# A change to a kernel

A Trainium2 kernel in Tile for eight cores. Each change is traced through the code before it is run; then its result is given, and at the end why.

## The inputs

From the reference program:

~~~python
D_MODEL = 1024
BATCH = 1
SEQ = 1024
DEPTH = 1
HEAD_DIM = 64
N_Q_HEADS = 8
N_KV_HEADS = 2
Q_PER_KV = N_Q_HEADS // N_KV_HEADS
ATTN_WIDTH = N_Q_HEADS * HEAD_DIM
KV_WIDTH = N_KV_HEADS * HEAD_DIM
WINDOW = 128
BLOCK = 128
N_BUCKETS = 32
MAX_DISTANCE = 128
SSM_HEAD_DIM = 64
SSM_HEADS = 8
SSM_GROUPS = 2
HEADS_PER_GROUP = SSM_HEADS // SSM_GROUPS
SSM_WIDTH = SSM_HEADS * SSM_HEAD_DIM
D_STATE = 128
CONV_K = 4
CHUNK = 128
XBC_WIDTH = SSM_WIDTH + 2 * SSM_GROUPS * D_STATE
MIX_WIDTH = ATTN_WIDTH + SSM_WIDTH
IN_WIDTH = ATTN_WIDTH + 2 * KV_WIDTH + SSM_WIDTH + XBC_WIDTH + SSM_HEADS
D_FF = -(-8 * D_MODEL // (3 * 256)) * 256
EPS = 1e-6
kernel_name = "hymba_swa_sink_ssd_adaln_block"
_first_inputs = setup_float32
_narrow_inputs = setup_float32
~~~

The reference program's inputs, by name, type and shape, before any split over the cores:

~~~text
x: bfloat16 [1, 1024, 1024]
c: bfloat16 [1, 1024]
ada_w: bfloat16 [1, 1024, 6144]
ada_b: bfloat16 [1, 6144]
norm1: bfloat16 [1, 1024]
w_in: bfloat16 [1, 1024, 2312]
conv_w: bfloat16 [1, 4, 1024]
conv_b: bfloat16 [1, 1024]
dt_bias: bfloat16 [1, 8]
A_log: bfloat16 [1, 8]
D_skip: bfloat16 [1, 8]
sinks: bfloat16 [1, 8]
attn_out_norm: bfloat16 [1, 512]
ssm_out_norm: bfloat16 [1, 512]
w_o: bfloat16 [1, 1024, 1024]
norm2: bfloat16 [1, 1024]
w_gate_up: bfloat16 [1, 1024, 5632]
w_down: bfloat16 [1, 2816, 1024]
rel_bias: bfloat16 [32, 8]
final_norm: bfloat16 [1024]
~~~

## The kernel

This version passes the check below. Parts that the changes do not touch are left out, as marked.

~~~python
from contextlib import ExitStack
import ml_dtypes
import numpy as np
from concourse import bass, mybir
from concourse.libnrt import (
    TRN2_NUM_CORES_PER_NODE as NODE,
    PhysicalAddress,
    get_dma_mask_from_physical,
    logical_to_physical_core_id,
)
I32 = mybir.dt.int32
BF, F16, F32 = mybir.dt.bfloat16, mybir.dt.float16, mybir.dt.float32
F = mybir.ActivationFunctionType
A = mybir.AluOpType
AX = mybir.AxisListType.X
EPS = 1e-6
NEG = -1.0e30
ALL8 = ("core_a", "core_b", "hbm")
def input_shard_spec():
    return {
        "c": (None, ALL8),
        "ada_w": (None, ALL8, None),
# ... lines 23 to 31 left out
def _bucket(dist):
    n = np.maximum(dist, 0)
    large = 16 + (np.log(np.maximum(n, 1) / 16) / np.log(128 / 16) * 16).astype(np.int32)
    return np.where(n < 16, n, np.minimum(large, 31)).astype(np.int32)
# ... lines 36 to 50 left out
    flags = np.zeros((8, 128, 16), np.float32)
# ... lines 52 to 60 left out
        flags[r] = row
# ... lines 62 to 65 left out
def _phys(lg, n4):
    return logical_to_physical_core_id(lg, n4, trn_type="TRN2")
# ... lines 68 to 73 left out
        def route(rank, base=base, n4=n4, me=me):
            to = _phys(base + rank, n4)
            pa = PhysicalAddress.from_phys(to)
            return dict(pid=pa.pnc, routing_id=pa.rid, dma_engine_mask=get_dma_mask_from_physical(me, to))
        def incoming(rank, base=base, n4=n4, me=me):
            return bin(get_dma_mask_from_physical(_phys(base + rank, n4), me)).count("1")
        yield r, route, incoming
def kernel(tc, ins, outs):
    nc = tc.nc
    V, S, G, T = nc.vector, nc.scalar, nc.gpsimd, nc.tensor
# ... lines 84 to 89 left out
    ins = {k: v[:] for k, v in ins.items()}
    EXPLN, TANH = "natural_log_exp_and_others", "exp_and_others"
    ET = mybir.EngineType
    es = ExitStack()
    with es:
        cp = es.enter_context(tc.sbuf_pool(name="cp", bufs=1))
        wk = es.enter_context(tc.sbuf_pool(name="wk", bufs=2))
        pp = es.enter_context(tc.psum_pool(name="pp", bufs=8))
        dp = es.enter_context(tc.tile_pool(name="dp", bufs=1, space=bass.MemoryType.DRAM))
        def ps(shape, dt=F32, name="ps"):
            return pp.tile(shape, dt, name=name, tag="b")
        def ct(shape, dt, name, tag=None):
            return cp.tile(shape, dt, name=name, tag=tag or name)
        def after(a, *bs):
            for b in bs:
                tc.add_manual_dep(
                    a.ins,
                    b.ins.name,
                    mybir.DependencyInfo(mybir.DependencyClass.Sync, mybir.DependencyReason.DATA),
                    reason="order",
                )
# ... lines 111 to 140 left out
        nc.scalar.dma_start(out=relb[0:32, :], in_=ins["rel_bias"])
        def ld(dst, src, depth=2, gate=None):
            d = nc.sync.dma_start(out=dst, in_=src)
            if len(queue) >= depth:
                after(d, queue[-depth])
            if gate is not None:
                after(d, gate)
            queue.append(d)
# ... lines 149 to 166 left out
        cbx = ins["conv_b"][0, bass.ds(gpar * 256, 256)].rearrange("(u f) -> u f", u=2)
        cbb = ins["conv_b"][0].rearrange("(s f) -> s f", f=256)[2:4, bass.ds(gpar * 128, 128)]
        G.dma_start(out=prB[16:18, :], in_=cbx)
        G.dma_start(out=prB[18:20, :], in_=cbb)
# ... lines 171 to 173 left out
        slow = mats[:, 384:512]
        kz = ct([128, 2, 384], F16, "kz")
        V.memset(kz[:], 0.0)
        eps = ct([128, 1], F32, "eps")
        V.memset(eps[:], EPS)
        ones1 = ct([1, 128], BF, "ones1")
        V.memset(ones1[:], 1.0)
        ones16 = ct([128, 256], F16, "ones16")
        V.memset(ones16[:], 1.0)
        nhalf = ct([128, 4], F32, "nhalf")
        G.memset(nhalf[:], -0.5)
        onesf = ct([128, 128], F32, "onesf")
        V.memset(onesf[:], 1.0)
        def rstd(dst, ms):
            n = ms.shape[-1]
            l = wk.tile([128, 4], F32, name="lnr")
            S.activation(l[:, 0:n], ms, F.Ln, bias=eps[:])
            S.activation(dst, l[:, 0:n], F.Exp, scale=-0.5)
        def rsq(dst, ms):
            G.tensor_tensor(dst, ms, nhalf[:, 0 : ms.shape[-1]], A.pow)
        def sum_eps(dst, src, wgt, scale=1.0):
            j_ = wk.tile([128, 256], BF, name="sj")
            V.tensor_tensor_reduce(j_[:, 0 : src.shape[-1]], src, wgt, scale, EPS, A.mult, A.add, dst)
        ce = ct([128, 1], F32, "ce")
        cond = ct([128, 1], F16, "cond")
        S.activation(ce[:], c_in[:], F.Exp, scale=-1.0)
        hrow = ct([1, 16], BF, "hrow")
        hnames = ("dt_bias", "A_log", "D_skip", "sinks")
        for n in range(2):
            nc.scalar.dma_start(out=hrow[:, 4 * n : 4 * n + 4], in_=ins[hnames[n]])
        V.tensor_scalar(ce[:], ce[:], 1.0, None, A.add)
        V.reciprocal(ce[:], ce[:])
        V.tensor_tensor(cond[:], ce[:], c_in[:], A.mult)
        kzf = kz[:].rearrange("p e f -> p (e f)")
        def warm(*ns):
            p_ = ps([128, 512], name="warm")
            for n in ns:
                T.matmul(p_[:, 0:n], kzf[:, 0:128], kzf[:, 0:n], start=True, stop=True)
        warm(512, 512, 512)
        pm = ps([128, 16], name="pm")
        for j in range(16):
            T.matmul(pm[:, j : j + 1], ada[:, j * 128 : j * 128 + 128], cond[:], start=True, stop=True)
        pf = ps([4, 384], name="pf")
        T.matmul(pf[:], relb[:], oh[:], start=True, stop=True)
        warm(512, 512, 512, 512)
        prC = ct([12, 128], BF, "prC")
# ... lines 220 to 225 left out
        fdr = dp.tile([4, 384], BF, name="fdr")
        sq = ct([128, 1024], BF, "sq")
        sqv = ct([128, 1024], BF, "sqv", "diag")
        ss = ct([128, 4], F32, "ss")
        rs = ct([128, 3], F32, "rs")
        def square_v(dst, src, acc):
            V.tensor_tensor_reduce(dst, src, src, 1.0 / 1024, 0.0, A.mult, A.add, acc)
        square_v(sqv[:], xt[:, 2, :], ss[:, 2:3])
        V.tensor_copy(fb[:], pf[:])
        G.dma_start(out=fdr[:], in_=fb[:])
        id16 = ct([128, 128], F16, "id16")
        G.tensor_copy(id16[:], ident)
        bias = ct([128, 4, 256], BF, "bias")
        fd = fdr[:]
        win_ap = bass.AP(tensor=fd.tensor, offset=fd.offset + 1, ap=[[1, 128], [384, 4], [1, 256]])
        win = ins["w_in"][0].rearrange("(k p) c -> p k c", p=128)
        wx = ct([128, 8, 512], BF, "wx")
        wq = ct([128, 8, 384], BF, "wq")
        wv = ct([128, 8, 64], BF, "wv")
        wz = ct([128, 8, 260], BF, "wz")
        ld(wx[:, :, 0:256], win[:, :, bass.ds(par * 256 + 1280, 256)], 8, gate=m1_ready)
        flags = ct([128, 16], F32, "flags")
        nc.sync.dma_start(out=flags[:], in_=flags_d[bass.ds(pid, 1), :, :].rearrange("o p f -> (o p) f"))
        ld(wz[:, :, 256:260], win[:, :, bass.ds(par * 4 + 2304, 4)], 8)
        ld(wx[:, :, 256:384], win[:, :, bass.ds(par * 128 + 1792, 128)], 8)
        for n in range(2, 4):
            nc.sync.dma_start(out=hrow[:, 4 * n : 4 * n + 4], in_=ins[hnames[n]])
        ld(mats[:, 128:512], mats_d[:, 128:512], 4)
        ld(wq[:, :, 0:256], win[:, :, bass.ds(par * 256, 256)], 4)
        ld(wq[:, :, 256:320], win[:, :, bass.ds(par * 64 + 512, 64)], 4)
        ld(bias[:], win_ap, 4)
        ld(wx[:, :, 384:512], win[:, :, bass.ds(par * 128 + 2048, 128)], 3)
        ld(ada[:, 2048:4096], ins["ada_w"][0, :, 2048:4096], 3)
        ld(ada[:, 4096:6144], ins["ada_w"][0, :, 4096:6144], 3)
        ld(wv[:], win[:, :, bass.ds(par * 64 + 640, 64)], 3)
        blk = ct([8, 2, 512], BF, "blk")
        wo = ct([128, 4, 1024], BF, "wo")
        wov = ins["w_o"][0]
        def load_mid(gate):
            ld(wz[:, :, 0:256], win[:, :, bass.ds(par * 256 + 768, 256)], 3, gate=gate)
            nc.sync.dma_start(out=prC[0:2, :], in_=row(ins["attn_out_norm"], 2))
            nc.sync.dma_start(out=prC[2:4, :], in_=row(ins["ssm_out_norm"], 2))
            nc.sync.dma_start(out=prC[4:12, :], in_=row(ins["norm2"], 8))
            nc.sync.dma_start(out=blk[:].rearrange("p h f -> p (h f)"), in_=blk_d[:, :])
            for f, o in ((2, 512), (3, 640), (0, 0), (1, 128)):
                ld(wo[:, f, :], wov[bass.ds(par * 256 + o, 128), :], 4)
        wgu_in = ins["w_gate_up"][0].rearrange("(k p) c -> p k c", p=128)
        wg = ct([128, 8, 1408], BF, "wg")
        wu = ct([128, 8, 1408], BF, "wu")
        wd = ct([128, 11, 1024], BF, "wd")
        wdv = ins["w_down"][0].rearrange("(t p) d -> p t d", p=128)
        fnb = ct([128, 1024], BF, "fnb")
        fn_ap = ins["final_norm"]
        late_loads = []
        for o, n in ((0, 256), (256, 256), (512, 448), (960, 448)):
            late_loads.append((wg[:, :, o : o + n], wgu_in[:, :, bass.ds(par * 1408 + o, n)]))
            late_loads.append((wu[:, :, o : o + n], wgu_in[:, :, bass.ds(par * 1408 + 2816 + o, n)]))
        for f in range(0, 11, 3):
            n = min(3, 11 - f)
            late_loads.append((wd[:, f : f + n, :], wdv[:, f : f + n, :]))
        late_loads.append((fnb[:], bass.AP(tensor=fn_ap.tensor, offset=fn_ap.offset, ap=[[0, 128], [1, 1024]])))
        late_loads.reverse()
        def load_more(n, gate=None, depth=2):
            for _ in range(min(n, len(late_loads))):
                dst, src = late_loads.pop()
                ld(dst, src, depth, gate=gate)
                gate = None
        ptp = ps([128, 56], BF, "ptp")
        T.transpose(ptp[:], prA[:], mats[0:56, 0:56])
        ptb = ps([128, 20], BF, "ptb")
        T.transpose(ptb[:], prB[:], mats[0:20, 0:20])
        warm(512, 512, 256)
        S.activation(sq[:], xt[:, 1, :], F.Square, scale=1.0 / 32, accum_out=ss[:, 1:2])
        S.activation(sq[:], xt[:, 0, :], F.Square, scale=1.0 / 32, accum_out=ss[:, 0:1])
        pc = ct([128, 56], F32, "pc")
        V.tensor_copy(pc[:], ptp[:])
        pcb = ct([128, 20], F32, "pcb")
        V.tensor_copy(pcb[:], ptb[:])
        diag = ct([128, 20, 128], BF, "diag")
        def taps(u, e=V):
            for k in range(5):
                c_ = 16 + u if k == 4 else 2 * k + u if u < 2 else 6 + 2 * k + u
                e.tensor_scalar(diag[:, 4 * k + u, :], ident, pcb[:, c_ : c_ + 1], 0.5, A.mult, A.mult)
        mod = ct([128, 48], F32, "mod")
        a1 = ct([128, 8], F32, "a1")
        V.tensor_reduce(mod[:, 0:16], ag1[:].rearrange("p r j -> p j r"), AX, A.add)
        V.tensor_tensor(mod[:, 0:16], mod[:, 0:16], pc[:, 0:16], A.add)
        rstd(rs[:], ss[:, 0:3])
        dgx = ct([128, 3, 128], F16, "dgx")
        for t in (1, 2):
            V.tensor_scalar(dgx[:, t, :], ident, rs[:, t : t + 1], None, A.mult)
        S.activation(dgx[:, 0, :], ident, F.Copy, scale=rs[:, 0:1])
        V.scalar_tensor_tensor(a1[:], mod[:, 8:16], 1.0, pc[:, 48:56], A.add, A.mult)
        triuf = ct([128, 128], F32, "triuf")
        taps(0, G)
        taps(1, G)
        G.tensor_copy(triuf[:], triu)
        taps(2, G)
        hT = ct([128, 8, 384], F16, "hT")
        pxt = []
        for k in range(8):
            p_ = ps([128, 384], name="pxt")
            for t in (1, 2, 0):
                o = t * 128
                T.matmul(p_[:, o : o + 128], xt[:, t, k * 128 : k * 128 + 128], dgx[:, t, :], start=True, stop=True)
            pxt.append(p_)
        for k in range(8):
            if k % 2 == 0:
                V.tensor_scalar(hT[:, k, :], pxt[k][:], a1[:, k : k + 1], mod[:, k : k + 1], A.mult, A.add)
            else:
                S.activation(hT[:, k, :], pxt[k][:], F.Identity, bias=mod[:, k : k + 1], scale=a1[:, k : k + 1])
        def b2(ap):
            return ap.unsqueeze(1).to_broadcast([128, 2, 4])
        def jr(ap):
            return ap.rearrange("p (j r) -> p j r", r=4)
        def b64(ap, n=4):
            return ap.unsqueeze(2).to_broadcast([128, n, 64])
        def hv(ap):
            return ap.rearrange("p (r d) -> p r d", d=64)
        qT = ct([128, 2, 256], F16, "qT")
        at = [{}, {}]
        pk = {}
        def kproj_mm(k0, k1):
            if k0 == 0:
                pk[0] = ps([128, 384], name="pk")
            for k in range(k0, k1):
                T.matmul(pk[0][:], wq[:, k, 256:384], hT[:, k, :], start=k == 0, stop=k == 7)
        def kproj_out():
            S.activation(kz[0:64, 0, :], pk[0][0:64, :], F.Copy)
            S.activation(kz[64:128, 1, :], pk[0][64:128, :], F.Copy)
        def qproj(j):
            pq = [ps([128, 128], name="pq") for _ in range(2)]
            at[j]["pq"] = pq
            for u in range(2):
                for k in range(8):
                    T.matmul(
                        pq[u][:],
                        wq[:, k, u * 128 : u * 128 + 128],
                        hT[:, k, 128 + j * 128 : 256 + j * 128],
                        start=k == 0,
                        stop=k == 7,
                    )
        def qproj_out(j):
            pq = at[j]["pq"]
            for u in range(2):
                S.activation(qT[:, u, j * 128 : j * 128 + 128], pq[u][:], F.Copy, scale=0.125)
        bias0 = ct([128, 4, 256], BF, "bias0")
        sb = ct([128, 4, 256], F32, "sb")
        xbT = ct([128, 4, 264], F16, "xbT")
        px = {}
        def x_mm(u, k):
            T.matmul(px[u][:], wx[:, k, u * 128 : u * 128 + 128], hT[:, k, 125:384], start=k == 0, stop=k == 7)
        def x_out(u, e=V):
            if e is S:
                S.activation(xbT[:, u, 0:3], px[u][:, 0:3], F.Copy, scale=flags[:, 1:2])
                S.activation(xbT[:, u, 3:259], px[u][:, 3:259], F.Copy)
            else:
                V.tensor_scalar(xbT[:, u, 0:3], px[u][:, 0:3], flags[:, 1:2], None, A.mult)
                V.tensor_copy(xbT[:, u, 3:259], px[u][:, 3:259])
        ya = ct([128, 2, 256], F16, "ya")
        ssA = ct([128, 2], F32, "ssA")
        def scores(j):
            a = at[j]
            a["nm"] = wk.tile([128, 4], F32, name="nm")
            a["esk"] = wk.tile([128, 4], F32, name="esk")
            a["rsum"] = wk.tile([128, 4], F32, name="rsum")
            a["s"] = []
            for u in range(2):
                p_ = ps([128, 2, 256], name="pscore")
                a["s"].append(p_)
                for e in range(2):
                    h = 2 * u + e
                    T.matmul(
                        p_[:, e, :],
                        qT[:, u, j * 128 : j * 128 + 128],
                        kz[:, e, j * 128 : j * 128 + 256],
                        start=True,
                        stop=True,
                    )
        def rowmax_u(j, u):
            a = at[j]
            for e in range(2):
                h = 2 * u + e
                b_ = (bias0, bias)[j][:, h, ::-1]
                V.tensor_tensor_reduce(
                    sb[:, h, :], a["s"][u][:, e, :], b_, -1.0, nsnk[:, h : h + 1], A.add, A.min, a["nm"][:, h : h + 1]
                )
        def rowmax_fin(j, u):
            a = at[j]
            h = slice(2 * u, 2 * u + 2)
            V.tensor_tensor(a["esk"][:, h], snk[:, h], a["nm"][:, h], A.add)
        def probs_u(j, u):
            rowmax_u(j, u)
            rowmax_fin(j, u)
            probs(j, 2 * u, 2 * u + 2)
        def probs(j, h0=0, h1=4):
            a = at[j]
            if h0 == 0:
                a["P"] = wk.tile([128, 4, 256], F16, name="Pm", tag="a")
            for h in range(h0, h1):
                S.activation(
                    a["P"][:, h, :],
                    sb[:, h, :],
                    F.Exp,
                    scale=-1.0,
                    bias=a["nm"][:, h : h + 1],
                    accum_out=a["rsum"][:, h : h + 1],
# ... lines 433 to 435 left out
        def ptrans(j):
            a = at[j]
            ppt = ps([128, 4, 128], F16, "ppt")
            ppt2 = ps([128, 4, 128], F16, "ppt")
            for h in range(4):
                for s_ in range(2):
                    T.transpose(
                        (ppt, ppt2)[h // 2][:, 2 * (h % 2) + s_, :], a["P"][:, h, s_ * 128 : s_ * 128 + 128], id16[:]
                    )
            a["ppt"] = ppt, ppt2
        def ptcopy(j):
            a = at[j]
            a["PT"] = wk.tile([128, 8, 128], F16, name="PT", tag="b")
            V.tensor_copy(a["PT"][:, 0:4, :], a["ppt"][0][:])
            S.activation(a["PT"][:, 4:8, :], a["ppt"][1][:], F.Copy)
            V.tensor_tensor(a["rsum"][:], a["rsum"][:], a["esk"][:], A.add)
            V.reciprocal(a["rsum"][:], a["rsum"][:])
        def pvalue(j):
            a = at[j]
            po = ps([128, 4, 64], name="po")
            for h in range(4):
                for s_ in range(2):
                    T.matmul(po[:, h, :], a["PT"][:, 2 * h + s_, :], vt[:, j + s_, :], start=s_ == 0, stop=s_ == 1)
            V.tensor_tensor(hv(ya[:, j, :]), po[:], b64(a["rsum"][:]), A.mult)
            sj = wk.tile([128, 256], BF, name="sj")
            at[j]["ss_ready"] = S.activation(sj[:], ya[:, j, :], F.Square, scale=512 ** -0.5, accum_out=ssA[:, j : j + 1])
            s_ = sem()
            n_ = cc.remote_dma_broadcast_einops(agA[:, j, :], ssA[:, j : j + 1], remote_sem=s_, repeat="R p f -> S p (R f)")
            cc.wait_inc(s_, n_, acquire=[agA[:, j, :]])
        ltd = ct([128, 2, 2, 4, 128], BF, "ltd")
        def decay_ops(j, n0, n1):
            for n in range(n0, n1):
                for hl, r in ((n // 4, n % 4),):
                    d = (dtA, dlo)[hl]
                    sc = d[:, 4 * j + r : 4 * j + r + 1]
                    if j:
                        S.activation(ltd[:, j, hl, r, :], triu, F.Copy, scale=sc)
                    else:
                        G.tensor_scalar(ltd[:, j, hl, r, :], triu, sc, None, A.mult)
        xcT = ct([128, 4, 256], BF, "xcT")
        cv = {}
        def conv_mm(u):
            pcv = ps([128, 256], name="pcv")
            cv[u] = pcv
            T.matmul(pcv[:], diag[:, 16 + u, :], ones16[:], start=True, stop=False)
            for k in (3, 2, 1, 0):
                T.matmul(pcv[:], diag[:, 4 * k + u, :], xbT[:, u, k : k + 256], start=False, stop=k == 0)
        def conv_act(u):
            th = wk.tile([128, 256], F32, name="th", tag="c")
            S.activation(th[:], cv[u][:], F.Tanh)
            V.scalar_tensor_tensor(xcT[:, u, :], th[:], 1.0, cv[u][:], A.add, A.mult)
        def mod2_send():
            pm2 = ps([128, 32], name="pm2")
            for j in range(32):
                T.matmul(pm2[:, j : j + 1], ada[:, 2048 + j * 128 : 2176 + j * 128], cond[:], start=True, stop=True)
            m2 = ct([128, 32], F32, "m2")
            at[0]["m2"] = S.activation(m2[:], pm2[:], F.Copy)
            s_ = sem()
            n2 = cc.remote_dma_broadcast_einops(ag2[:], m2[:], remote_sem=s_, repeat="R p f -> S p R f")
            cc.wait_inc(s_, n2, acquire=[ag2[:]])
        g16 = ct([128, 32], F16, "g16")
        red = ct([128, 2, 32], F32, "red")
        def mod2_recv():
            V.tensor_reduce(red[:, 0, :], ag2[:].rearrange("p r j -> p j r"), AX, A.add)
            G.tensor_tensor(mod[:, 16:48], red[:, 0, :], pc[:, 16:48], A.add)
            G.tensor_copy(g16[:, 0:8], mod[:, 16:24])
        def mod2_rest():
            G.tensor_copy(g16[:, 24:32], mod[:, 24:32])
            G.tensor_scalar(red[:, 1, 0:8], mod[:, 32:40], 1.0, None, A.add)
            G.tensor_tensor(g16[:, 16:24], red[:, 1, 0:8], pcn[:, 4:12], A.mult)
            G.tensor_scalar(g16[:, 8:16], mod[:, 40:48], 0.5, None, A.mult)
        sh8 = ct([8, 128], F16, "sh8")
        def shift_rows():
            pg = ps([8, 128], F16, name="psh")
            T.transpose(pg[:], g16[:, 24:32], id16[:])
            S.activation(sh8[:], pg[:], F.Copy)
        def spread_h(n, hf, dst, later=False):
            pg = ps([128, 512], name="pg")
            for j in range(4):
                c_ = n * 8 + hf * 4 + j
                T.matmul(
                    pg[:, j * 128 : j * 128 + 128],
                    g16[:, c_ : c_ + 1].to_broadcast([128, 128]),
                    id16[:],
                    start=True,
                    stop=True,
                )
            def copy():
                S.activation(dst[:, hf * 512 : hf * 512 + 512], pg[:], F.Copy)
            if later:
                return copy
            copy()
        mid2 = ct([128, 7, 256], BF, "mid2")
        xdt, xdec, Br = mid2[:, 0:2], mid2[:, 2:5], mid2[:, 5].rearrange("p (j f) -> p j f", j=2)
        xr = ct([128, 2, 256], BF, "xr")
        flat2 = lambda ap: ap.rearrange("p j f -> p (j f)")
        zs = ct([128, 2, 256], F32, "zs")
        def zproj(j, pz=None):
            if pz is None:
                pz = ps([128, 256], name="pz")
            for k in range(8):
                T.matmul(pz[:, 0:256], hT[:, k, 128 + j * 128 : 256 + j * 128], wz[:, k, 0:256], start=k == 0, stop=k == 7)
            return pz
        def zsilu(j, src):
            zsilu_s(j, src)
            zsilu_v(j, src)
        def zsilu_s(j, src):
            at[j]["zth"] = wk.tile([128, 256], F16, name="zth")
            S.activation(at[j]["zth"][:], src, F.Tanh, scale=0.5)
        def zsilu_v(j, src):
            th = at[j]["zth"]
            V.scalar_tensor_tensor(zs[:, j, :], th[:], 1.0, src, A.add, A.mult)
        mid = ct([128, 3, 1024], BF, "mid", "wx")
        W = mid[:, 0].rearrange("p (j r f) -> p j r f", j=2, r=4)
        mst = mid[:, 1:3].rearrange("p j f -> p (j f)")[:, 0:1536].rearrange("p (j q f) -> p j q f", j=2, q=3)
        def ssd_mats_mm(j):
            pb = ps([128, 4, 128], name="pb")
            for hl in range(2):
                T.matmul(
                    pb[:].rearrange("p r f -> p (r f)"),
                    slow,
                    ltd[:, j, hl].rearrange("p r f -> p (r f)"),
                    start=hl == 0,
                    stop=hl == 1,
                )
            return pb
        def ssd_mats_exp(j, pb):
            L = wk.tile([128, 4, 128], BF, name="L", tag="b")
            S.activation(L[:], pb[:], F.Exp)
            at[j]["L"] = L
        def ssd_mats(j):
            ssd_mats_exp(j, ssd_mats_mm(j))
        def ssd_cb(j):
            cs = slice(j * 128, j * 128 + 128)
            pcb_ = ps([128, 128], name="pcb")
            T.matmul(pcb_[:], xcT[:, 2, cs], xcT[:, 3, cs], start=True, stop=True)
            at[j]["cb"] = pcb_
        def ssd_w(j):
            cbm = wk.tile([128, 128], BF, name="cbm")
            V.tensor_tensor(cbm[:], at[j]["cb"][:], triu, A.mult)
            V.tensor_tensor(W[:, j], at[j]["L"][:], cbm[:].unsqueeze(1).to_broadcast([128, 4, 128]), A.mult)
        def ssd_y(j):
            py = ps([128, 256], name="py")
            for r in range(4):
                o = slice(r * 64, r * 64 + 64)
                T.matmul(py[:, o], W[:, j, r, :], xdt[:, j, o], start=True, stop=False)
                T.matmul(py[:, o], dI[:, r, :], xr[:, j, o], start=False, stop=True)
            at[j]["py"] = py
        wts = ct([128, 2, 3, 4], F32, "wts")
        De = ct([128, 3, 4], F32, "De")
        agDq = agD[:].rearrange("p (q g) f -> p q g f", g=2)
        fl4 = lambda c_: flags[:, c_ : c_ + 3].unsqueeze(2).to_broadcast([128, 3, 4])
        def carry_weights():
            G.tensor_tensor(De[:], agDq[:, 0:3, bass.ds(gpar, 1), :].rearrange("p q g f -> p q (g f)"), fl4(2), A.mult)
            G.tensor_tensor(De[:], De[:], fl4(5), A.add)
            G.tensor_copy(wts[:, 0], fl4(2))
            G.tensor_tensor(wts[:, 0, 1, :], wts[:, 0, 1, :], De[:, 2, :], A.mult)
            G.tensor_tensor(De[:, 1, :], De[:, 1, :], De[:, 2, :], A.mult)
            G.tensor_tensor(wts[:, 0, 0, :], wts[:, 0, 0, :], De[:, 1, :], A.mult)
            G.tensor_tensor(wts[:, 1], wts[:, 0], cd[:, 0, :].unsqueeze(1).to_broadcast([128, 3, 4]), A.mult)
        yT = ct([128, 2, 4, 128], BF, "yT")
        agTq = agT[:].rearrange("p (q g) f -> p q g f", g=2)
        def carry(j):
            m_ = mst[:, j].rearrange("p q (r d) -> p q r d", d=64)
            src = agTq[:, 0:3, bass.ds(vpar, 1), :].rearrange("p q g (r d) -> p q (g r) d", d=64)
            V.tensor_tensor(m_, src, wts[:, j].unsqueeze(3).to_broadcast([128, 3, 4, 64]), A.mult)
        def state_out(j):
            cs = slice(j * 128, j * 128 + 128)
            pyo = ps([128, 256], name="pyo")
            at[j]["pyo"] = pyo
            if j:
                T.matmul(pyo[:], xcT[:, 3, cs], S0[:], start=True, stop=False)
            for q in range(3):
                T.matmul(pyo[:], xcT[:, 3, cs], mst[:, j, q, :], start=(q == 0 and j == 0), stop=q == 2)
        def mix_gate(j, between=None):
            pyo = at[j]["pyo"]
            yg = wk.tile([128, 256], F32, name="yg", tag="c")
            at[j]["yg"] = yg
            V.tensor_tensor(hv(yg[:]), hv(pyo[:]), b64(ecd[:, 4 * j : 4 * j + 4]), A.mult)
            V.tensor_tensor(yg[:], at[j]["py"][:], yg[:], A.add)
            if between is not None:
                between()
            V.tensor_tensor(yg[:], yg[:], zs[:, j, :], A.mult)
        def attn_stat(j):
            ra = wk.tile([128, 1], F32, name="ra")
            at[j]["ra"] = ra
            sum_eps(ra[:], agA[:, j, :], flags[:, 8:16])
            rsq(ra[:], ra[:])
        def attn_dg(j):
            ra = at[j]["ra"]
            dg = wk.tile([128, 128], F16, name="dg")
            V.tensor_scalar(dg[:], id16[:], ra[:], None, A.mult)
            at[j]["dg"] = dg
        def mix_norm(j, between=None):
            yg = at[j]["yg"]
            rr = wk.tile([128, 1], F32, name="rr")
            sum_eps(rr[:], yg[:], yg[:], 1.0 / 1024)
            rsq(rr[:], rr[:])
            if between is not None:
                between()
            yn = wk.tile([128, 256], F16, name="yns")
            V.tensor_scalar(yn[:], yg[:], rr[:], None, A.mult)
            at[j]["yn"] = yn
        def mix_stat(j):
            yg = at[j]["yg"]
            rab = wk.tile([128, 2], F32, name="rab")
            at[j]["rab"] = rab
            sum_eps(rab[:, 1:2], yg[:], yg[:], 1.0 / 1024)
            sum_eps(rab[:, 0:1], agA[:, j, :], flags[:, 8:16])
            rsq(rab[:], rab[:])
        def mix_apply(j):
            yg, rab = at[j]["yg"], at[j]["rab"]
            yn = wk.tile([128, 256], F16, name="yns")
            V.tensor_scalar(yn[:], yg[:], rab[:, 1:2], None, A.mult)
            at[j]["yn"] = yn
            dg = wk.tile([128, 128], F16, name="dg")
            V.tensor_scalar(dg[:], id16[:], rab[:, 0:1], None, A.mult)
            at[j]["dg"] = dg
        def mix_alloc(j):
            at[j]["pt"] = ps([128, 2, 128], F16, "pty"), ps([128, 2, 128], name="pty")
        def mix_t(j):
            yn, dg = at[j]["yn"], at[j]["dg"]
            pt, pt2 = at[j]["pt"]
            for u in range(2):
                T.transpose(pt[:, u, :], yn[:, u * 128 : u * 128 + 128], id16[:])
            for u in range(2):
                T.matmul(pt2[:, u, :], ya[:, j, u * 128 : u * 128 + 128], dg[:], start=True, stop=True)
            for u in range(2):
                V.tensor_scalar(yT[:, j, 2 + u, :], pt[:, u, :], pcn[:, 2 + u : 3 + u], None, A.mult)
            for u in range(2):
                S.activation(yT[:, j, u, :], pt2[:, u, :], F.Copy, scale=pcn[:, u : u + 1])
        tx_ready = {}
        PARTS = [[(0, 512), (512, 768), (768, 1024)], [(0, 512), (512, 1024)]]
        def w_out_part(j, n):
            lo, hi = PARTS[j][n]
            p_ = ps([128, 512], name="pw")
            v = p_[:, 0 : hi - lo]
            for f in (2, 3, 0, 1):
                T.matmul(v, yT[:, j, f, :], wo[:, f, lo:hi], start=f == 2, stop=f == 1)
            tx_ready[j, n] = V.tensor_tensor(tx[j][:, lo:hi], v, gb[:, 0, lo:hi], A.mult)
            return p_
        def swap(dst, src, cuts):
            ss_ = [sem() for _ in cuts]
            for r, route, incoming in _arms(tc, [ET.Pool]):
                to = route(r ^ 1)
                for s_, (a, b) in zip(ss_, cuts):
                    cc.remote_dma(dst[:, a:b], src[:, a:b], remote_sem=s_, **to)
            for s_, (a, b) in zip(ss_, cuts):
                cc.wait_inc(s_, 16, acquire=[dst[:, a:b]], expected_ns=2000)
# ... lines 685 to 688 left out
        HALVES = [(0, 512), (512, 1024)]
        CUTS = [(0, 512), (512, 832), (832, 1024)]
        def add_own(dst, a, b, lo, hi, e=V):
            e.tensor_tensor(dst[:, lo:hi], a[:, lo:hi], b[:, lo:hi], A.add)
        def shift_start(j):
            fin[j]["pt"] = []
            for hf in range(2):
                pt = ps([128, 4, 128], name="pth")
                if j == 0:
                    T.matmul(pt[:].rearrange("p k f -> p (k f)"), sh8[:], blk[:, hf, :], start=True, stop=False)
                fin[j]["pt"].append(pt)
        hs = [slice(0, 512), slice(512, 1024)]
        def ffn_in(j):
            s2 = wk.tile([128, 3], F32, name="s2")
            x1a = wk.tile([128, 1024], BF, name="x1a", tag="a")
            fin[j]["x1a"] = x1a
            r1 = wk.tile([128, 1], F32, name="r1f")
# ... lines 706 to 717 left out
        def ffn_dg(j):
            dg = wk.tile([128, 128], F16, name="dg")
            V.tensor_scalar(dg[:], id16[:], fin[j]["r1"][:], None, A.mult)
            fin[j]["dg"] = dg
        def ffn_in2(j):
            dg, x1a = fin[j]["dg"], fin[j]["x1a"]
            rows = slice(j * 128, j * 128 + 128)
            for hf in range(2):
                pt = fin[j]["pt"][hf]
                for k_ in range(4):
                    c_ = slice((hf * 4 + k_) * 128, (hf * 4 + k_) * 128 + 128)
                    T.matmul(pt[:, k_, :], x1a[:, c_], dg[:], start=j == 1, stop=j == 1 or k_ == 3)
                if j and not hf:
                    sh = mod[:, 24:28].unsqueeze(2).to_broadcast([128, 4, 128])
                    V.tensor_tensor(h2T[:, 0:4, rows], pt[:], sh, A.add)
                elif j:
                    for k_ in range(4):
                        S.activation(h2T[:, 4 + k_, rows], pt[:, k_, :], F.Identity, bias=mod[:, 28 + k_ : 29 + k_])
                elif hf:
                    V.tensor_copy(h2T[:, 4:8, rows], pt[:])
                else:
                    S.activation(h2T[:, 0:4, rows], pt[:], F.Copy)
        up = {}
        def up_mm(j, i0):
            rows = slice(j * 128, j * 128 + 128)
            pgu = ps([128, 2, 2, 128], name="pgu")
            up[j, i0] = pgu
            for i in range(min(2, 11 - i0)):
                for w_, wt in ((0, wg), (1, wu)):
                    for k in range(8):
                        T.matmul(
                            pgu[:, w_, i, :],
                            wt[:, k, (i0 + i) * 128 : (i0 + i) * 128 + 128],
                            h2T[:, k, rows],
                            start=k == 0,
                            stop=k == 7,
                        )
        def up_act(j, i0):
            rows = slice(j * 128, j * 128 + 128)
            n = min(2, 11 - i0)
            pgu = up[j, i0]
            sg = wk.tile([128, 2, 128], F32, name="sg", tag="c")
            S.activation(sg[:, 0:n, :], pgu[:, 0, 0:n, :], F.Tanh, scale=0.5)
            V.scalar_tensor_tensor(sg[:, 0:n, :], sg[:, 0:n, :], 1.0, pgu[:, 0, 0:n, :], A.add, A.mult)
            V.tensor_tensor(actT[:, i0 : i0 + n, rows], sg[:, 0:n, :], pgu[:, 1, 0:n, :], A.mult)
        def ffn_up(j, i0):
            up_mm(j, i0)
            up_act(j, i0)
        def ffn_down(j, a, b):
            p_ = ps([128, 512], name="pd")
            for f in range(11):
                T.matmul(p_[:, 0 : b - a], actT[:, f, j * 128 : j * 128 + 128], wd[:, f, a:b], start=f == 0, stop=f == 10)
            V.tensor_tensor(td[:, j, a:b], p_[:, 0 : b - a], gb[:, 1, a:b], A.mult)
        def down0_mm(f0, f1):
            for f in range(f0, f1):
                for hf in range(2):
                    T.matmul(down0[hf][:], actT[:, f, 0:128], wd[:, f, hs[hf]], start=f == 0, stop=f == 10)
        def down0_out():
            for hf in range(2):
                V.tensor_tensor(td[:, 0, hs[hf]], down0[hf][:], gb[:, 1, hs[hf]], A.mult)
        def final_start(j, cuts):
            fin[j]["s2"] = wk.tile([128, 4], F32, name="s2")
            fin[j]["xf"] = wk.tile([128, 1024], BF, name="xf", tag="a")
        def final_sum(j, cuts, n):
            a, b = cuts[n]
            V.tensor_tensor(x1[:, j, a:b], x1[:, j, a:b], rx2[:, j, a:b], A.add)
            acc = fin[j]["s2"][:, n : n + 1]
            if b - a < 256:
                square_v(sq[:, a:b], x1[:, j, a:b], acc)
            else:
                S.activation(sq[:, a:b], x1[:, j, a:b], F.Square, scale=1.0 / 32, accum_out=acc)
        def final_scale(j, cuts, n):
            a, b = cuts[n]
            V.tensor_tensor(fin[j]["xf"][:, a:b], x1[:, j, a:b], fnb[:, a:b], A.mult)
        def final(j, cuts, between=None):
            n = len(cuts)
            r1 = wk.tile([128, 1], F32, name="r1f")
            sum_eps(r1[:], fin[j]["s2"][:, 0:n], onesf[:, 0:n])
            if between is not None:
                between()
            rsq(r1[:], r1[:])
            for n_, o in enumerate((vpar * 512, 512 - vpar * 512)):
                V.tensor_scalar(yo[:, j, n_, :], fin[j]["xf"][:, bass.ds(o, 512)], r1[:], None, A.mult)
# ... lines 801 to 816 left out
            px[u] = ps([128, 259], name="px")
        def dt_mm(k):
            for j in range(2):
                T.matmul(
                    pdt[:, 4 * j : 4 * j + 4],
                    hT[:, k, 128 + j * 128 : 256 + j * 128],
                    wz[:, k, 256:260],
                    start=k == 0 and j == 0,
                    stop=k == 7 and j == 1,
                )
        phb = ps([128, 16], name="phb")
        hb = ct([128, 16], F32, "hb")
        steps = [dt_mm, lambda k: x_mm(0, k), lambda k: x_mm(1, k)]
        for s_ in range(8):
            for a, step in enumerate(steps):
# ... lines 832 to 834 left out
            if s_ == 5:
                T.matmul(phb[:], ones1[:], hrow[:], start=True, stop=True)
        V.tensor_copy(hb[:], phb[:])
        dtb, alg, dsk, snk = (hb[:, 4 * n : 4 * n + 4] for n in range(4))
        nsnk = ct([128, 4], F32, "nsnk")
        ea = ct([128, 4], F32, "ea")
        S.activation(ea[:], alg, F.Exp)
        px[2] = ps([128, 259], name="px")
        for k in range(8):
            x_mm(2, k)
        dtr = ct([128, 8], F32, "dtr")
        V.tensor_tensor(jr(dtr[:]), jr(pdt[:]), b2(dtb), A.add)
        ax = ct([128, 8], F32, "ax")
        V.scalar_tensor_tensor(ax[:], dtr[:], -1.0, dtr[:], A.mult, A.max)
        S.activation(ax[:], ax[:], F.Exp, scale=-1.0)
        x_out(0)
        S.activation(ax[:], ax[:], F.Ln, bias=1.0)
        S.preload_act_table_set(TANH)
        x_out(1)
        dt_ = ct([128, 8], F32, "dt_")
        V.scalar_tensor_tensor(dt_[:], dtr[:], 0.0, ax[:], A.max, A.add)
        dtA = ct([128, 8], F32, "dtA")
        V.scalar_tensor_tensor(jr(dtA[:]), jr(dt_[:]), -1.0, b2(ea[:]), A.mult, A.mult)
        conv_mm(0)
        pa = ps([128, 16], name="pa")
        T.matmul(pa[:, 0:8], triuf[:], dtA[:], start=True, stop=True)
        T.matmul(pa[:, 8:16], onesf[:], dtA[:], start=True, stop=True)
        x_out(2)
        acs = ct([128, 16], F32, "acs")
        V.tensor_copy(acs[:], pa[:])
        dec = ct([128, 12], F32, "dec")
        V.tensor_tensor(dec[:, 4:12], acs[:, 8:16], acs[:, 0:8], A.subtract)
        V.tensor_tensor(dec[:, 0:4], dec[:, 4:8], acs[:, 12:16], A.add)
        conv_mm(1)
        ecd = ct([128, 16], F32, "ecd")
        S.activation(ecd[:], acs[:], F.Exp)
        cd = jr(ecd[:, 8:16])
        conv_act(0)
        Dp = ct([128, 4], F32, "Dp")
        V.tensor_tensor(Dp[:], cd[:, 0, :], cd[:, 1, :], A.mult)
# ... lines 875 to 877 left out
        S.activation(dec[:], dec[:], F.Exp)
        V.tensor_copy(wq[:, :, 320:384], wq[:, :, 256:320])
        conv_mm(2)
        conv_act(1)
        dtd = ct([128, 12], F32, "dtd")
        V.tensor_tensor(dtd[:, 0:4], dec[:, 0:4], dt_[:, 0:4], A.mult)
        V.tensor_tensor(dtd[:, 4:8], dec[:, 8:12], dt_[:, 4:8], A.mult)
        conv_act(2)
        dI = ct([128, 4, 128], BF, "dI")
        for r in range(4):
            S.activation(dI[:, r, :], ident, F.Copy, scale=dsk[:, r : r + 1])
        dbf = ct([128, 8], BF, "dbf")
        dlo = ct([128, 8], F32, "dlo")
# ... lines 891 to 895 left out
        for u in range(2):
            for j in range(2):
                T.transpose(ptx[:, j, u * 128 : u * 128 + 128], xcT[:, u, j * 128 : j * 128 + 128], ident)
        px_v = hv(ptx[:].rearrange("p j f -> p (j f)"))
        V.tensor_tensor(hv(flat2(xdec[:, 0:2, :])), px_v, b64(dtd[:, 0:8], 8), A.mult)
        V.tensor_tensor(hv(flat2(xdt)), px_v, b64(dt_[:], 8), A.mult)
        kproj_mm(0, 4)
        ptB = ps([128, 2, 128], BF, "ptB")
        for j in range(2):
            T.transpose(ptB[:, j, :], xcT[:, 2, j * 128 : j * 128 + 128], ident)
        S.activation(Br, ptB[:], F.Copy)
        kproj_mm(4, 8)
        pT = ps([128, 256], name="pT")
        for j in range(2):
# ... lines 910 to 914 left out
        cc.wait_inc(s_, nT, acquire=[agT[:]])
        decay_ops(0, 4, 8)
        carry_weights()
        kproj_out()
        qproj(0)
        qproj_out(0)
        S.activation(xr[:], ptx[:], F.Copy)
        decay_ops(1, 0, 2)
        V.tensor_scalar(nsnk[:], snk, -1.0, None, A.mult)
        V.tensor_scalar(bias0[:, :, 128:256], bias[:, :, 128:256], flags[:, 0:1], None, A.add)
        load_mid(Tm_ready)
        load_more(1, None, 4)
        scores(0)
        taps(3)
        probs_u(0, 0)
        probs_u(0, 1)
        px[3] = ps([128, 259], name="px")
        for k in range(8):
            x_mm(3, k)
        x_out(3)
        mid = ct([128, 3, 1024], BF, "mid", "wx")
        W = mid[:, 0].rearrange("p (j r f) -> p j r f", j=2, r=4)
        mst = mid[:, 1:3].rearrange("p j f -> p (j f)")[:, 0:1536].rearrange("p (j q f) -> p j q f", j=2, q=3)
        carry(0)
        pb = ssd_mats_mm(0)
        vt = ct([128, 3, 64], F16, "vt")
        pv = ps([128, 3, 64], name="pv")
        for t in range(3):
            for k in range(8):
                T.matmul(pv[:, t, :], hT[:, k, t * 128 : t * 128 + 128], wv[:, k, :], start=k == 0, stop=k == 7)
        conv_mm(3)
        conv_act(3)
        ssd_mats_exp(0, pb)
        S.activation(vt[:], pv[:], F.Copy)
        ptrans(0)
        ptcopy(0)
        zproj_out = zproj(0)
        ssd_cb(0)
        ssd_w(0)
        zsilu_s(0, zproj_out[:])
        decay_ops(1, 2, 5)
        pvalue(0)
        state_out(0)
        ssd_y(0)
        mix_gate(0, lambda: zsilu_v(0, zproj_out[:]))
        mod2_send()
        decay_ops(1, 5, 8)
        pn = ps([128, 12], BF, "pn")
        T.transpose(pn[:], prC[:], mats[0:12, 0:12])
        pcn = ct([128, 12], F32, "pcn")
        load_more(3, at[0]["m2"])
        qproj(1)
        qproj_out(1)
        pz1 = zproj(1)
        late = ct([128, 6, 1024], BF, "late", "ada")
        td, yo = late[:, 0:2], late[:, 2:4].rearrange("p j (h f) -> p j h f", h=2)
        a2b = late[:, 4].bitcast(F16)
        tx = {0: late[:, 5], 1: late[:, 3]}
        gb = ct([128, 2, 1024], F16, "gb", "diag")
        mix_stat(0)
        mod2_recv()
        V.tensor_copy(pcn[:], pn[:])
        V.tensor_scalar(pcn[:, 2:4], pcn[:, 2:4], 0.5, None, A.mult)
        V.tensor_tensor(dtd[:, 8:12], dec[:, 4:8], dt_[:, 0:4], A.mult)
        mod2_rest()
        zsilu_s(1, pz1[:])
        mix_apply(0)
        zsilu_v(1, pz1[:])
        mix_alloc(0)
        mix_t(0)
        V.tensor_tensor(hv(xdec[:, 2, :]), hv(xr[:, 0, :]), b64(dtd[:, 8:12]), A.mult)
        carry(1)
        spread_h(0, 0, gb[:, 0])
        spread_h(0, 1, gb[:, 0])
        w_out_part(0, 0)
        shift_rows()
        spread_h(2, 0, a2b)
        w_out_part(0, 1)
        w_out_part(0, 2)
        spread_h(2, 1, a2b)
        swap(rx[:, 0], tx[0], PARTS[0])
        load_more(99, tx_ready[0, 1])
        add_own(xs[0], xt[:, 1], tx[0], *PARTS[0][2], G)
        for lo, hi in PARTS[0][0:2]:
            add_own(xs[0], xt[:, 1], tx[0], lo, hi)
        h2T = ct([128, 8, 256], F16, "h2T", "wq")
        actT = ct([128, 11, 256], BF, "actT", "hT")
        ffn_in(0)
        ssd_mats(1)
        scores(1)
        shift_start(0)
        ffn_dg(0)
        rowmax_u(1, 0)
        pS = ps([128, 256], name="pS")
        T.matmul(pS[:], Br[:, 0, :], xdec[:, 2, :], start=True, stop=True)
        S0 = ct([128, 256], BF, "S0")
        S.activation(S0[:], pS[:], F.Copy)
        ssd_cb(1)
        spread_h(1, 0, gb[:, 1])
        gb1_copy = spread_h(1, 1, gb[:, 1], True)
        ffn_in2(0)
        state_out(1)
        gb1_copy()
        rowmax_fin(1, 0)
        rowmax_u(1, 1)
        rowmax_fin(1, 1)
        probs(1)
        up_mm(0, 0)
        ssd_w(1)
        up_act(0, 0)
        up_mm(0, 2)
        ssd_y(1)
        ptrans(1)
        mix_gate(1)
        up_act(0, 2)
        ptcopy(1)
        up_mm(0, 4)
        pvalue(1)
        mix_norm(1)
        up_act(0, 4)
        up_mm(0, 6)
        up_act(0, 6)
        attn_stat(1)
        attn_dg(1)
        up_mm(0, 8)
        mix_alloc(1)
        mix_t(1)
        up_act(0, 8)
        up_mm(0, 10)
        for n in range(2):
            w_out_part(1, n)
        up_act(0, 10)
        swap(rx[:, 1], tx[1], PARTS[1])
# ... lines 1048 to 1088 left out
~~~

## The check

Each version is built for the chip and then run in the instruction-level simulator with its race detector on. The run must end, and the outputs must be finite and agree with the reference within bounds. A version can fail by a data race, a semaphore race, a deadlock, NaN or inf, wrong values, a read of memory that it has not written, or a refusal by the build. The simulator fills memory that was never written with NaN and refuses most reads of bytes that still belong to an earlier tile. Tile gives a tile its slot at its first write; tiles of one tag take their slots in the order in which the code first writes them, while other ready work may be reordered; a deadlock over slots is found when the kernel is built.

## Change 1, to the kernel above

~~~diff
--- before.py
+++ after.py
@@ -272,7 +272,6 @@
         wgu_in = ins["w_gate_up"][0].rearrange("(k p) c -> p k c", p=128)
         wg = ct([128, 8, 1408], BF, "wg")
         wu = ct([128, 8, 1408], BF, "wu")
-        wd = ct([128, 11, 1024], BF, "wd")
         wdv = ins["w_down"][0].rearrange("(t p) d -> p t d", p=128)
         fnb = ct([128, 1024], BF, "fnb")
         fn_ap = ins["final_norm"]
@@ -280,10 +279,6 @@
         for o, n in ((0, 256), (256, 256), (512, 448), (960, 448)):
             late_loads.append((wg[:, :, o : o + n], wgu_in[:, :, bass.ds(par * 1408 + o, n)]))
             late_loads.append((wu[:, :, o : o + n], wgu_in[:, :, bass.ds(par * 1408 + 2816 + o, n)]))
-        for f in range(0, 11, 3):
-            n = min(3, 11 - f)
-            late_loads.append((wd[:, f : f + n, :], wdv[:, f : f + n, :]))
-        late_loads.append((fnb[:], bass.AP(tensor=fn_ap.tensor, offset=fn_ap.offset, ap=[[0, 128], [1, 1024]])))
         late_loads.reverse()
         def load_more(n, gate=None, depth=2):
             for _ in range(min(n, len(late_loads))):
@@ -345,14 +340,14 @@
         qT = ct([128, 2, 256], F16, "qT")
         at = [{}, {}]
         pk = {}
-        def kproj_mm(k0, k1):
+        def kproj_mm(k0, k1, a=0, b=256):
             if k0 == 0:
-                pk[0] = ps([128, 384], name="pk")
+                pk[a] = ps([128, 256], name="pk")[:, 0 : b - a]
             for k in range(k0, k1):
-                T.matmul(pk[0][:], wq[:, k, 256:384], hT[:, k, :], start=k == 0, stop=k == 7)
-        def kproj_out():
-            S.activation(kz[0:64, 0, :], pk[0][0:64, :], F.Copy)
-            S.activation(kz[64:128, 1, :], pk[0][64:128, :], F.Copy)
+                T.matmul(pk[a], wq[:, k, 256:384], hT[:, k, a:b], start=k == 0, stop=k == 7)
+        def kproj_out(a=0, b=256):
+            S.activation(kz[0:64, 0, a:b], pk[a][0:64, :], F.Copy)
+            S.activation(kz[64:128, 1, a:b], pk[a][64:128, :], F.Copy)
         def qproj(j):
             pq = [ps([128, 128], name="pq") for _ in range(2)]
             at[j]["pq"] = pq
@@ -373,15 +368,13 @@
         sb = ct([128, 4, 256], F32, "sb")
         xbT = ct([128, 4, 264], F16, "xbT")
         px = {}
-        def x_mm(u, k):
-            T.matmul(px[u][:], wx[:, k, u * 128 : u * 128 + 128], hT[:, k, 125:384], start=k == 0, stop=k == 7)
-        def x_out(u, e=V):
-            if e is S:
-                S.activation(xbT[:, u, 0:3], px[u][:, 0:3], F.Copy, scale=flags[:, 1:2])
-                S.activation(xbT[:, u, 3:259], px[u][:, 3:259], F.Copy)
-            else:
+        def x_mm(u, k, a=0, b=259):
+            T.matmul(px[u][:, a:b], wx[:, k, u * 128 : u * 128 + 128], hT[:, k, 125 + a : 125 + b], start=k == 0, stop=k == 7)
+        def x_out(u, a=0, b=259):
+            if a == 0:
                 V.tensor_scalar(xbT[:, u, 0:3], px[u][:, 0:3], flags[:, 1:2], None, A.mult)
-                V.tensor_copy(xbT[:, u, 3:259], px[u][:, 3:259])
+                a = 3
+            V.tensor_copy(xbT[:, u, a:b], px[u][:, a:b])
         ya = ct([128, 2, 256], F16, "ya")
         ssA = ct([128, 2], F32, "ssA")
         def scores(j):
@@ -474,16 +467,16 @@
                         G.tensor_scalar(ltd[:, j, hl, r, :], triu, sc, None, A.mult)
         xcT = ct([128, 4, 256], BF, "xcT")
         cv = {}
-        def conv_mm(u):
-            pcv = ps([128, 256], name="pcv")
+        def conv_mm(u, a=0, b=256):
+            pcv = ps([128, 256], name="pcv")[:, 0 : b - a]
             cv[u] = pcv
-            T.matmul(pcv[:], diag[:, 16 + u, :], ones16[:], start=True, stop=False)
+            T.matmul(pcv, diag[:, 16 + u, :], ones16[:, a:b], start=True, stop=False)
             for k in (3, 2, 1, 0):
-                T.matmul(pcv[:], diag[:, 4 * k + u, :], xbT[:, u, k : k + 256], start=False, stop=k == 0)
-        def conv_act(u):
+                T.matmul(pcv, diag[:, 4 * k + u, :], xbT[:, u, a + k : b + k], start=False, stop=k == 0)
+        def conv_act(u, a=0, b=256):
             th = wk.tile([128, 256], F32, name="th", tag="c")
-            S.activation(th[:], cv[u][:], F.Tanh)
-            V.scalar_tensor_tensor(xcT[:, u, :], th[:], 1.0, cv[u][:], A.add, A.mult)
+            S.activation(th[:, a:b], cv[u], F.Tanh)
+            V.scalar_tensor_tensor(xcT[:, u, a:b], th[:, a:b], 1.0, cv[u], A.add, A.mult)
         def mod2_send():
             pm2 = ps([128, 32], name="pm2")
             for j in range(32):
@@ -545,7 +538,7 @@
         def zsilu_v(j, src):
             th = at[j]["zth"]
             V.scalar_tensor_tensor(zs[:, j, :], th[:], 1.0, src, A.add, A.mult)
-        mid = ct([128, 3, 1024], BF, "mid", "wx")
+        mid = ct([128, 3, 1024], BF, "mid", "wd")
         W = mid[:, 0].rearrange("p (j r f) -> p j r f", j=2, r=4)
         mst = mid[:, 1:3].rearrange("p j f -> p (j f)")[:, 0:1536].rearrange("p (j q f) -> p j q f", j=2, q=3)
         def ssd_mats_mm(j):
@@ -930,22 +923,25 @@
         probs_u(0, 1)
         px[3] = ps([128, 259], name="px")
         for k in range(8):
-            x_mm(3, k)
-        x_out(3)
-        mid = ct([128, 3, 1024], BF, "mid", "wx")
+            x_mm(3, k, 0, 131)
+        x_out(3, 0, 131)
+        mid = ct([128, 3, 1024], BF, "mid", "wd")
         W = mid[:, 0].rearrange("p (j r f) -> p j r f", j=2, r=4)
         mst = mid[:, 1:3].rearrange("p j f -> p (j f)")[:, 0:1536].rearrange("p (j q f) -> p j q f", j=2, q=3)
         carry(0)
         pb = ssd_mats_mm(0)
         vt = ct([128, 3, 64], F16, "vt")
-        pv = ps([128, 3, 64], name="pv")
-        for t in range(3):
-            for k in range(8):
-                T.matmul(pv[:, t, :], hT[:, k, t * 128 : t * 128 + 128], wv[:, k, :], start=k == 0, stop=k == 7)
-        conv_mm(3)
-        conv_act(3)
+        def vproj(t0, t1):
+            pv = ps([128, 3, 64], name="pv")[:, t0:t1, :]
+            for t in range(t0, t1):
+                for k in range(8):
+                    T.matmul(pv[:, t - t0, :], hT[:, k, t * 128 : t * 128 + 128], wv[:, k, :], start=k == 0, stop=k == 7)
+            return pv
+        pv = vproj(0, 2)
+        conv_mm(3, 0, 128)
+        conv_act(3, 0, 128)
         ssd_mats_exp(0, pb)
-        S.activation(vt[:], pv[:], F.Copy)
+        S.activation(vt[:, 0:2, :], pv, F.Copy)
         ptrans(0)
         ptcopy(0)
         zproj_out = zproj(0)
@@ -965,21 +961,26 @@
         load_more(3, at[0]["m2"])
         qproj(1)
         qproj_out(1)
-        pz1 = zproj(1)
+        kproj_mm(0, 8, 256, 384)
+        kproj_out(256, 384)
+        px[3] = ps([128, 259], name="px")
+        for k in range(8):
+            x_mm(3, k, 131, 259)
+        pv = vproj(2, 3)
+        S.activation(vt[:, 2:3, :], pv, F.Copy)
         late = ct([128, 6, 1024], BF, "late", "ada")
         td, yo = late[:, 0:2], late[:, 2:4].rearrange("p j (h f) -> p j h f", h=2)
         a2b = late[:, 4].bitcast(F16)
         tx = {0: late[:, 5], 1: late[:, 3]}
-        gb = ct([128, 2, 1024], F16, "gb", "diag")
+        gb = ct([128, 2, 1024], F16, "gb", "wx")
         mix_stat(0)
         mod2_recv()
         V.tensor_copy(pcn[:], pn[:])
         V.tensor_scalar(pcn[:, 2:4], pcn[:, 2:4], 0.5, None, A.mult)
         V.tensor_tensor(dtd[:, 8:12], dec[:, 4:8], dt_[:, 0:4], A.mult)
         mod2_rest()
-        zsilu_s(1, pz1[:])
+        x_out(3, 131, 259)
         mix_apply(0)
-        zsilu_v(1, pz1[:])
         mix_alloc(0)
         mix_t(0)
         V.tensor_tensor(hv(xdec[:, 2, :]), hv(xr[:, 0, :]), b64(dtd[:, 8:12]), A.mult)
@@ -987,10 +988,10 @@
         spread_h(0, 0, gb[:, 0])
         spread_h(0, 1, gb[:, 0])
         w_out_part(0, 0)
+        w_out_part(0, 1)
+        w_out_part(0, 2)
         shift_rows()
         spread_h(2, 0, a2b)
-        w_out_part(0, 1)
-        w_out_part(0, 2)
         spread_h(2, 1, a2b)
         swap(rx[:, 0], tx[0], PARTS[0])
         load_more(99, tx_ready[0, 1])
@@ -1005,16 +1006,20 @@
         shift_start(0)
         ffn_dg(0)
         rowmax_u(1, 0)
+        conv_mm(3, 128, 256)
         pS = ps([128, 256], name="pS")
         T.matmul(pS[:], Br[:, 0, :], xdec[:, 2, :], start=True, stop=True)
         S0 = ct([128, 256], BF, "S0")
         S.activation(S0[:], pS[:], F.Copy)
-        ssd_cb(1)
         spread_h(1, 0, gb[:, 1])
         gb1_copy = spread_h(1, 1, gb[:, 1], True)
+        pz1 = zproj(1)
         ffn_in2(0)
+        conv_act(3, 128, 256)
+        ssd_cb(1)
         state_out(1)
         gb1_copy()
+        zsilu(1, pz1[:])
         rowmax_fin(1, 0)
         rowmax_u(1, 1)
         rowmax_fin(1, 1)
@@ -1024,6 +1029,11 @@
         up_act(0, 0)
         up_mm(0, 2)
         ssd_y(1)
+        wd = ct([128, 11, 1024], BF, "wd")
+        for f in range(0, 11, 3):
+            n = min(3, 11 - f)
+            ld(wd[:, f : f + n, :], wdv[:, f : f + n, :])
+        ld(fnb[:], bass.AP(tensor=fn_ap.tensor, offset=fn_ap.offset, ap=[[0, 128], [1, 1024]]))
         ptrans(1)
         mix_gate(1)
         up_act(0, 2)
~~~

### Trace

**Step 1. The diff, hunk by hunk.**
- `wd` and its loads, and the `fnb` load, leave `late_loads`.
- `kproj_mm` and `kproj_out` take a column range. `pk` is keyed by `a`, and its tile shrinks to [128, 256].
- `x_mm` and `x_out` take a range, and the `e` argument goes.
- `conv_mm` and `conv_act` take a range. `cv[u]` becomes a slice.
- `mid` moves from tag "wx" to tag "wd", in both declarations.
- `x_mm(3)`, `x_out(3)`, the value projection and `conv_mm(3)` run only for the first block.
- Second-block K, x and V work replaces `zproj(1)` after `qproj(1)`. `gb` moves from tag "diag" to "wx". `x_out(3, 131, 259)` takes the place of `zsilu_s(1)`, and `zsilu_v(1)` goes from there.
- `w_out_part(0, 1)` and `(0, 2)` move ahead of `shift_rows`.
- `conv_mm(3, 128, 256)`, `zproj(1)`, `conv_act`, `ssd_cb(1)` and `zsilu(1)` sit around `ffn_in2(0)`.
- `wd` is created and loaded after `ssd_y(1)`, and `fnb` is loaded there too.

**Step 2. Keys.** Is any key column read before it is written? `kproj_mm(0, 4)` makes `pk[0]`, and `kproj_mm(4, 8)` continues it with a=0: start at k=0, stop at k=7. `kproj_out()` writes kz 0:256. `scores(0)` reads `kz[:, e, 0:256]`. `kproj_mm(0, 8, 256, 384)` makes `pk[256]`, 128 columns wide, from hT 256:384, and `kproj_out(256, 384)` writes the matching kz columns. `scores(1)`, which reads 128:384, comes later in the code. Source and destination widths agree: 256 and 256, then 128 and 128.

**Step 3. The x channel and its convolution.** The first part fills px columns 0:131 from hT 125:256. `x_out(3, 0, 131)` writes xbT 0:3 with the flag, then 3:131. `conv_mm(3, 0, 128)` reads xbT `k : 128 + k`: k=3 gives 3:131 and k=0 gives 0:128. The halo is exactly covered.

The second part uses a fresh px tile, columns 131:259, from hT 256:384. Its end byte is 259·4 = 1036, inside a 2048-byte bank. `x_out(3, 131, 259)` skips the flag branch, as a is 131, and copies 131:259. `conv_mm(3, 128, 256)` reads 131:259 for k=3 and 128:256 for k=0. Columns 128:131 come from the first part. Every column has a writer ahead of its reader. The other calls, u=0 to 2, use defaults 0 and 259 and behave as before.

**Step 4. Convolution output.** `conv_act(3, 0, 128)` writes th 0:128 and reads the same range; the second call uses th 128:256. The `scalar_tensor_tensor` has one PSUM tensor, `cv[u]`, with th in SBUF. The Trainium skill's PSUM page allows a VectorE instruction at most one tensor input from PSUM, so the operands are legal.

`ssd_cb(0)` and `state_out(0)` use `xcT[:, 3, 0:128]`. `ssd_cb(1)` now follows `conv_act(3, 128, 256)`, and `state_out(1)` follows that. No reader of 128:256 precedes the writer.

**Step 5. Values.** `vproj(0, 2)` writes `pv[:, 0]` and `pv[:, 1]`, each group closed before the next starts in that bank. `vt[:, 0:2, :]` is copied. `pvalue(0)` reads vt blocks 0 and 1. `vproj(2, 3)` slices 2:3 and indexes t − t0 = 0, and vt block 2 is written before `pvalue(1)`, which reads 1 and 2. The shapes are [128, 2, 64] and [128, 1, 64] on both sides.

**Step 6. Tag "wx": can `gb` overwrite weights still needed?** The tag's written tiles are now wx, then gb. wx's last reader is `x_mm(3, k, 131, 259)`, after `qproj(1)`. gb's first write is `spread_h(0, 0, gb[:, 0])`, after `mix_t(0)`. The release of wx waits on those matmuls, which need hT and a px slot, neither of which depends on gb. No cycle exists. "diag" now keeps diag until `conv_mm(3, 128, 256)`, and the printed code puts no later tile in it.

**Step 7. Tag "wd".** The first `mid` is never written, since `W` and `mst` are rebound before `carry(0)`, so it takes no slot. The second `mid` is the first written. Its readers include `state_out(1)` for mst and `ssd_y(1)` for W. `ld(wd[:, f : f + n, :], ...)` follows `ssd_y(1)`: f=0 gives 0:3, f=3 gives 3:6, f=6 gives 6:9, f=9 gives 9:11. All 11 blocks are written.

Could the loads block something that `ssd_y(1)` needs? The remaining gate and up loads are issued earlier, by `load_more(99, tx_ready[0, 1])`. The exchange in `swap` is issued through `_arms(tc, [ET.Pool])`, not the sync queue. `queue[-2]` names earlier loads only. So no wait runs backwards.

**Step 8. Late loads.** Eight entries remain: 1 taken, then 3, then 4, which are all of wg and wu. No wd or fnb read is printed before the new loads. `down0_mm`, `ffn_down` and `final_scale` are closures that see `wd` when called. The calls fall in the omitted tail, after the loads.

**Step 9. Space.** "wx" stays max(8192, 4096) = 8192 bytes, "diag" stays 5120, and "wd" stays max(6144, 22528) = 22528. No growth results.

**Step 10. hT and wq reuse.** actT shares "hT", and its first write is in `up_act(0, 0)`. The moved `zproj(1)` precedes `ffn_in2(0)`, hence precedes that write. h2T shares "wq" and is first written in `ffn_in2(0)`; the late kproj reads wq well before. Both orders hold.

**Step 11. PSUM slots, eight.** Does the new holding of tiles starve one? Before `mix_alloc(0)`, pn and the second px are held, while pk and pv drain at once; pt and the second pt make four. In the later stretch: pscore 0 and 1, two pth, pcv, then pS, which drains; pg, which drains; the later pg; and pz1. Even if pscore 0 is counted, the held set at pz1 is 2 + 2 + 1 + 1 + 1 = 7. `rowmax_u(1, 0)` precedes these, so 6 is the true figure.

`ffn_in2(0)` frees the pth pair, and its operands need no new bank. `conv_act` frees pcv. Then pcb and pyo arrive beside pscore 1, the later pg and pz1: five. `gb1_copy` and `zsilu(1)` free two more before `up_mm(0, 0)`. The count never demands a ninth.

**Step 12. The "c" tag, two slots.** The order becomes yg(0), th, sg, yg(1), sg. yg(0) ends at `mix_apply(0)`, and th ends in `conv_act`. yg(1) is held while sg rotates through the other slot, until `mix_norm(1)`. Each new tile finds a slot whose last reader does not depend on it.

**Step 13. Remaining moves.** `zsilu(1)` writes zs block 1 before `mix_gate(1)` reads it. `w_out_part(0, 1)` and `(0, 2)` need gb block 0, which both `spread_h(0, ...)` calls have written. `shift_rows` keeps g16 from `mod2_rest` and still precedes `shift_start(0)`. `ffn_in` and `probs` are partly left out; neither is altered.

**Step 14. Weighing.** No fault was found. The riskiest new access is the load of `wd` over `mid`, closed by its place after `ssd_y(1)`, the last reader of W, with mst's last reader `state_out(1)` earlier. Next is `gb` over `wx`, closed by the late `x_mm(3)` preceding the first `spread_h`. The forecast is a pass, with residual risk in the unprinted tail.

Verdict before the run: it passes the check (chance of passing: 83 in 100).

### Result

The version passed the check.

## Why change 1 passed

A near version deadlocked:

~~~text
concourse.bass_interp.DeadlockException: Deadlock detected!
Tile mid_584 (needed by I-585, InstTensorTensor from kernel.py::599) is waiting for a slot of tag 'wx' of pool 'cp' (bufs=1); all of that tag's slots are held by wx_215.
If the tiles on a line above must be live at the same time, raise bufs= for their tag or give some of them another tag.
Core 0, ins I-615, InstTensorScalarPtr from kernel.py::484 deadlocked waiting for instruction I-585, InstTensorTensor from kernel.py::599 to start in instruction I-615
Core 0, ins I-630, InstTensorCopy from kernel.py::447 deadlocked waiting for instruction I-615, InstTensorScalarPtr from kernel.py::484 to start in instruction I-630
[cut]
~~~

From that version to this one (the hunks that bear on the fault; one other is left out):

~~~diff
--- before.py
+++ after.py
@@ -273,5 +273,4 @@
         wg = ct([128, 8, 1408], BF, "wg")
         wu = ct([128, 8, 1408], BF, "wu")
-        wd = ct([128, 11, 1024], BF, "wd")
         wdv = ins["w_down"][0].rearrange("(t p) d -> p t d", p=128)
         fnb = ct([128, 1024], BF, "fnb")
@@ -281,8 +280,4 @@
             late_loads.append((wg[:, :, o : o + n], wgu_in[:, :, bass.ds(par * 1408 + o, n)]))
             late_loads.append((wu[:, :, o : o + n], wgu_in[:, :, bass.ds(par * 1408 + 2816 + o, n)]))
-        for f in range(0, 11, 3):
-            n = min(3, 11 - f)
-            late_loads.append((wd[:, f : f + n, :], wdv[:, f : f + n, :]))
-        late_loads.append((fnb[:], bass.AP(tensor=fn_ap.tensor, offset=fn_ap.offset, ap=[[0, 128], [1, 1024]])))
         late_loads.reverse()
         def load_more(n, gate=None, depth=2):
@@ -931,5 +926,5 @@
             x_mm(3, k, 0, 131)
         x_out(3, 0, 131)
-        mid = ct([128, 3, 1024], BF, "mid", "wx")
+        mid = ct([128, 3, 1024], BF, "mid", "wd")
         W = mid[:, 0].rearrange("p (j r f) -> p j r f", j=2, r=4)
         mst = mid[:, 1:3].rearrange("p j f -> p (j f)")[:, 0:1536].rearrange("p (j q f) -> p j q f", j=2, q=3)
@@ -978,5 +973,5 @@
         a2b = late[:, 4].bitcast(F16)
         tx = {0: late[:, 5], 1: late[:, 3]}
-        gb = ct([128, 2, 1024], F16, "gb", "diag")
+        gb = ct([128, 2, 1024], F16, "gb", "wx")
         mix_stat(0)
         mod2_recv()
@@ -1035,4 +1030,9 @@
         up_mm(0, 2)
         ssd_y(1)
+        wd = ct([128, 11, 1024], BF, "wd")
+        for f in range(0, 11, 3):
+            n = min(3, 11 - f)
+            ld(wd[:, f : f + n, :], wdv[:, f : f + n, :])
+        ld(fnb[:], bass.AP(tensor=fn_ap.tensor, offset=fn_ap.offset, ap=[[0, 128], [1, 1024]]))
         ptrans(1)
         mix_gate(1)
~~~

The easiest place to break is slot reuse, because the second half of `x_mm(3, …)` now reads `wx` long after `carry(0)`. With one buffer per tag, a tile gets its slot at its first write.

In the near version `mid` kept tag 'wx'. The message says mid_584, needed by I-585 (an InstTensorTensor, likely the one in `carry`), waits for a slot held by wx_215. `wx` is released only after `x_mm(3, k, 131, 259)`. Those matmuls come later, and their `px[3]` takes a tag "b" slot after the `pyo` that `state_out(0)` fills from `mst`. That closing path is likely: the message prints only I-615 waiting on I-585 and I-630 on I-615.

Here `ct([128, 3, 1024], BF, "mid", "wd")` avoids that wait. The cost is that `wd` cannot be written until `mid` is finished, so its loads leave `late_loads` and follow `ssd_y(1)`, the last reader of `W`; `mst`'s last reader, `state_out(1)`, is earlier. `gb` takes "wx", first written by `spread_h(0, 0, gb[:, 0])` after the late `x_mm`. Left in "diag", its first write would have preceded `conv_mm(3, 128, 256)`, the last reader of `diag`: likely a second cycle. The near version also had `gb` there, but its message as printed names only `mid`.

The one-buffer tag rule comes from the message; the first-write rule is Tile's.

On a chip. No chip run of this version is shown, and a pass in the simulator leaves that open.

The trace in hindsight. The forecast was right. Steps 6 and 7 decided it: they place the last reader of `wx` before the first write of `gb`, and the last readers of `mid` before the `wd` loads. One count in step 11 is false: "the second pt make four". In code order `V.tensor_copy(pcn[:], pn[:])` and `x_out(3, 131, 259)` drain `pn` and `px` before `mix_alloc(0)`, leaving two held, not four; the bank verdict stands. Step 8 also errs in listing `final_scale` among the closures that see `wd`: it reads `fnb`, which is loaded at the same place, so the order it argues still holds. Recounted and sound: 1036 bytes, 8192, 5120 and 22528 bytes, eight late loads. The result settles the simulator's view of the doubt about the unprinted tail, where step 8 placed the calls of `down0_mm`, `ffn_down` and `final_scale` without seeing them.

To carry over. When a change defers the last read of a one-buffer tile, compare that read with the first write of every later tile of its tag, and where such a write comes earlier and the read depends on it, by data or by engine order, raise `bufs=` for the tag or move a tile to a tag where the order still holds.
